# AdaLN-modulated mLSTM block followed by a gated feed-forward network

A Trainium2 kernel in raw Bass, and a series of changes to it. Each change is traced through the code, then its result is given.

The kernel normalizes eight 128-token tiles of `x`, transposes and modulates them, and runs four mLSTM heads in chunks of 128 tokens. An output projection, a second norm and a gated feed-forward part follow. For projections TensorE multiplies operands that are split into a high and a low float32r part (`hH`/`hL`, `wH`/`wL`), in three products that accumulate in one PSUM bank. SP streams weight units through the single buffer `raw`, ScalarE takes most high parts and evacuates banks, VectorE takes most low parts and does the arithmetic, and GpSimd carries a share of the elementwise work. All order between engines comes from explicit counts on semaphores such as `w_L`, `m_L`, `n_hn`, `og_n` and `kwpt`.

## The inputs

The reference program's inputs, by name, type and shape:

~~~text
x: float32 [1, 1024, 1024]
c: float32 [1, 1024]
ada_w: float32 [1, 1024, 6144]
ada_b: float32 [1, 6144]
ml_w_in: float32 [1, 1024, 3080]
ml_b_if: float32 [1, 8]
ml_norm_w: float32 [1, 1024]
ml_w_out: float32 [1, 1024, 1024]
gdn_w_in: float32 [0, 1024, 6176]
gdn_conv_w: float32 [0, 4, 4096]
gdn_a_log: float32 [0, 16]
gdn_dt_bias: float32 [0, 16]
gdn_norm_w: float32 [0, 128]
gdn_w_out: float32 [0, 2048, 1024]
ffn_w_gate_up: float32 [1, 1024, 5632]
ffn_w_down: float32 [1, 2816, 1024]
final_norm_w: float32 [1024]
~~~

## The kernel

This version passes the check below. Parts that the changes do not touch are left out, as marked.

~~~python
from contextlib import ExitStack
import concourse.bass as bass
from concourse import mybir
F32 = mybir.dt.float32
F32R = mybir.dt.float32r
ALU = mybir.AluOpType
ACT = mybir.ActivationFunctionType
P = 128
D = 1024
S = 1024
NT = S // P
KD = D // P
NH = 4
DK = 128
DV = 256
DFF = 2816
NF = DFF // P
NG = NF // 2
HALF = 512
UW = 2 * D
EPS = 1e-6
CAP = 15.0
MASKED = 1e30
U_HEAD = 3
U_OUT = U_HEAD * NH
U_FF = U_OUT + 4
NU = U_FF + 3 * NG
POOL_X = (2, 5)
GATE_ROWS = 36
def build(nc, x, c_col, ada_first, ada_first_b, ada_rest, ada_rest_b, w_units, w_gates, b_if, norm_w, final_w, out,
          scan_rows, mod_rows):
    with ExitStack() as ctx:
        base = (nc.sbuf_base + 63) // 64 * 64
        ctx.enter_context(nc.sbuf_tensor("arena", [P, (212800 - 64) // 4], F32))
        def at(name, shape, offset, dt=F32):
            return nc.alloc_sbuf_tensor_at(name, shape, dt, offset=base + offset)
        hH = at("hH", [P, KD, S], 0, F32R)
        hL = at("hL", [P, KD, S], 32768, F32R)
        xnT = at("xnT", [P, KD, S], 32768)
        wH = at("wH", [P, 3, UW], 65536, F32R)
# ... lines 41 to 70 left out
        E = at("E", [P, 2, P], Z0)
        PT = at("PT", [P, 2, P], Z0 + 1024)
# ... lines 73 to 78 left out
        C = at("C", [P, DV + 1], Z0 + 10240)
# ... lines 80 to 102 left out
        bcol15 = at("bcol15", [P, 1], Y0 + 1440)
        mp = at("mp", [P, NT], Y0 + 1472)
        sqj = at("sqj", [P, DV], Y0 + 1504, mybir.dt.bfloat16)
        tmp = at("tmp", [P, 2, DV], Z0 + 8192)
        T_, NL, NB, A_, DD, M_, SI, MR = range(8)
        def row(n, p0=0, p1=NH):
            return rows[p0:p1, n, :]
        ST = [ctx.enter_context(nc.psum_tensor(f"ST{i}", [P, HALF], F32)) for i in range(2)]
        O = [ctx.enter_context(nc.psum_tensor(f"O{i}", [P, HALF], F32)) for i in range(2)]
        OP = [ctx.enter_context(nc.psum_tensor(f"OP{i}", [P, HALF], F32)) for i in range(2)]
        DC = ctx.enter_context(nc.psum_tensor("DC", [P, HALF], F32))
        AD = ctx.enter_context(nc.psum_tensor("AD", [P, HALF], F32))
        QK_BANKS = [O[0], O[1], ST[0], ST[1]]
        Y_BANKS = [OP[0], OP[1], DC, AD]
        XT_BANKS = [ST[0], ST[1], O[0], O[1]]
        MOD_BANKS = [DC, AD]
        GU_BANKS = [O[0], O[1], ST[0], ST[1]]
        def sem(name):
            return ctx.enter_context(nc.semaphore(name))
        c_in, bif_in, wg_in, b1_in = sem("c_in"), sem("bif_in"), sem("wg_in"), sem("b1_in")
        ada0_in = [sem(f"ada0_in{i}") for i in range(4)]
        x_in = [sem(f"x_in{i}") for i in range(NT)]
        x2_in = [sem(f"x2_in{i}") for i in range(4)]
        raw_in = sem("raw_in")
        ada_in = [sem(f"ada_in{i}") for i in range(2)]
        brow_in, rows_out, bc_in, nw_in, mod_out = (sem("brow_in"), sem("rows_out"), sem("bc_in"), sem("nw_in"),
                                                     sem("mod_out"))
        sc2_in, sh2_in, g1_in, g2_in, fw_in = sem("sc2_in"), sem("sh2_in"), sem("g1_in"), sem("g2_in"), sem("fw_in")
        out_done = sem("out_done")
        const_0, const_ok, ones_ok, rows_set = sem("const_0"), sem("const_ok"), sem("ones_ok"), sem("rows_set")
        c_act = sem("c_act")
        b1_ok, acc0_ok, mod1_mm, mod1_ok = sem("b1_ok"), sem("acc0_ok"), sem("mod1_mm"), sem("mod1_ok")
        xT_ok = [sem(f"xT_ok{j}") for j in range(2)]
        n_hnp = sem("norm_scaled_pool")
        m_x, m_H, m_L, sc2_ok = sem("modulated"), sem("modulated_H"), sem("modulated_L"), sem("sc2_ok")
        n_ms, n_var, n_sd, n_rstd, n_hn, n_sh, n_tr, n_H, n_L = (
            sem(f"norm_{s}") for s in ("ms", "var", "sd", "rstd", "scaled", "shifted", "transposed", "H", "L"))
        w_H, w_L, w_scaled = sem("w_H"), sem("w_L"), sem("w_scaled")
        wg_zero, wg_H, wg_L, gates_mm = sem("wg_zero"), sem("wg_H"), sem("wg_L"), sem("gates_mm")
        b15_ok, g_act, g_dve, rT_mm, rT_cp, thr_ok = (sem("b15_ok"), sem("g_act"), sem("g_dve"), sem("rT_mm"),
                                                      sem("rT_cp"), sem("thr_ok"))
        qk_mm, qk_ev, v_mm, v_ev, v_one = sem("qk_mm"), sem("qk_ev"), sem("v_mm"), sem("v_ev"), sem("v_one")
        masked, e_ok, st_mm, kwpt, qs_ok = sem("masked"), sem("e_ok"), sem("st_mm"), sem("kwpt"), sem("qs_ok")
        op_mm, th_ok, gate_ok = sem("op_mm"), sem("th_ok"), sem("gate_ok")
        o_mm, dc_mm, c_ok = sem("o_mm"), sem("dc_mm"), sem("c_ok")
        den_ok, rden_ok, hc_ok, hms_ok, hg_ok = sem("den_ok"), sem("rden_ok"), sem("hc_ok"), sem("hms_ok"), sem("hg_ok")
# ... lines 149 to 155 left out
        def slot(k):
            return k % 3
        def unit_weights(k, width):
            return tuple(w[:, slot(k), :].rearrange("p (k n) -> p k n", n=width) for w in (wH, wL))
        def piece(t, i):
            return t[:, i * D:(i + 1) * D]
        def og_banks(t):
            return (O[0], DC) if t == 0 else (ST, O)[1 - t % 2]
        def four(v, t0):
            return v[:].rearrange("p (h t) -> p h t", t=NT)[:, :, t0:t0 + 4]
        block = ctx.enter_context(nc.Block())
        @block.sync
        def _(sp):
            def load_unit(u, first=False):
                if not first:
                    sp.wait_ge(w_L, u * 2)
                src = w_units[u] if isinstance(u, int) else w_units[bass.ds(u, 1), :, :].rearrange("a p n -> (a p) n")
                sp.dma_start(raw[:], src).then_inc(raw_in, 16)
            sp.dma_start(craw[:], c_col).then_inc(c_in, 16)
            def ada_first_tile(k):
                if k >= 4:
                    sp.wait_ge(acc0_ok, KD * (k - 3))
                sp.dma_start(ada0[:, k % 4], ada_first[k]).then_inc(ada0_in[k % 4], 16)
# ... lines 179 to 190 left out
            def ada_item(h, i, first):
                if not (first and i < 2):
                    sp.wait_ge(acc_ok, h * 16 + i - 1)
                sp.dma_start(ada[:, i % 2, :],
                               ada_rest[bass.ds(h * 16 + i, 1), :, :].rearrange("a p n -> (a p) n")
                               if not first else ada_rest[i]).then_inc(ada_in[i % 2], 16)
            def mod_store(n):
                sp.wait_ge(ad_ev, n + 1)
                sp.dma_start(mod_rows[bass.ds(n, 1), :] if not isinstance(n, int) else mod_rows[n:n + 1, :],
                             adarow[0:1, :]).then_inc(mod_out, 16)
            def ada_bias(h, half, first):
                if not (first and half == 0):
                    mod_store(h * 2 + half - 1)
                sp.dma_start(brow[0:1, :], ada_rest_b[bass.ds(h * 2 + half, 1), :] if not first
                               else ada_rest_b[half:half + 1, :]).then_inc(brow_in, 16)
            def head(h, first):
                load_unit(h * 3 + 3)
                if first:
                    sp.wait_ge(rows_out, 32)
                    m_src, s_src, n_src = scan_rows[0, 0:1, :], scan_rows[1, 0:1, :], norm_w[0:1, :]
                else:
                    sp.wait_ge(gate_ok, h * NT)
                    m_src, s_src = (scan_rows[i, bass.ds(h, 1), :] for i in range(2))
                    n_src = norm_w[bass.ds(h, 1), :]
                sp.dma_start(Mb[:], m_src.to_broadcast([P, S])).then_inc(bc_in, 16)
                sp.dma_start(sI[:], s_src.to_broadcast([P, S])).then_inc(bc_in, 16)
                sp.dma_start(nwb[:], n_src.to_broadcast([P, DV])).then_inc(nw_in, 16)
                ada_bias(h, 0, first)
                ada_item(h, 0, first)
                ada_item(h, 1, first)
                load_unit(h * 3 + 4)
                for i in range(2, 16):
                    ada_item(h, i, first)
                    if i == 12:
                        load_unit(h * 3 + 5)
                        ada_bias(h, 1, first)
# ... lines 227 to 247 left out
        def _(pool):
            nc.gpsimd.memset(ones[:], 1.0).then_inc(ones_ok, 1)
            nc.gpsimd.memset(ident[:], 0.0).then_inc(const_0, 1)
            nc.gpsimd.memset(maskb[:], 0.0).then_inc(const_0, 1)
            nc.gpsimd.memset(bcol[:], 0.0).then_inc(const_0, 1)
            pool.wait_ge(const_0, 3)
            nc.gpsimd.affine_select(out=ident[:], in_=ident[:], compare_op=ALU.not_equal, fill=1.0, base=0,
                                    pattern=[[-1, P]], channel_multiplier=1).then_inc(const_ok, 1)
            nc.gpsimd.affine_select(out=maskb[:], in_=maskb[:], compare_op=ALU.is_ge, fill=MASKED, base=0,
                                    pattern=[[1, P]], channel_multiplier=-1).then_inc(const_ok, 1)
            pool.dma_start(bcol[0:NH, :], b_if[0:NH, :]).then_inc(bif_in, 16)
            pool.dma_start(bcol[32:32 + NH, :], b_if[NH:2 * NH, :]).then_inc(bif_in, 16)
            for t in POOL_X:
                pool.wait_ge(n_rstd, t + 1)
                nc.gpsimd.tensor_scalar(xin[:, t, :], xin[:, t, :], rstd[:, t:t + 1], None,
                                        ALU.mult).then_inc(n_hnp, 1)
            pool.wait_ge(wg_in, 16)
            pool.wait_ge(wg_zero, 2)
            wgH, wgL = (w[:, 2, 0:KD * P].rearrange("p (k n) -> p k n", n=P)[:, :, 0:GATE_ROWS] for w in (wH, wL))
            nc.gpsimd.tensor_copy(wgH, wg_raw[:]).then_inc(wg_H, 1)
            pool.wait_ge(wg_H, 1)
            nc.gpsimd.tensor_tensor(wgL, wg_raw[:], wgH.bitcast(F32), ALU.subtract).then_inc(wg_L, 1)
            for k in range(1, KD):
                for half in range(2):
                    cols = slice(half * HALF, (half + 1) * HALF)
                    pool.wait_ge(m_H, 2 * k + half + 1)
                    if k == 1 and half == 0:
                        pool.wait_ge(m_L, 2)
                    nc.gpsimd.tensor_tensor(hL[:, k, cols], xnT[:, k, cols], hH[:, k, cols].bitcast(F32),
# ... lines 277 to 282 left out
            nc.gpsimd.memset(rows[0:NH, MR, 0:S:P], 0.0).then_inc(rows_set, 1)
            def head_norm(t):
                pool.wait_ge(h_rs, 2 * (t // 4) + 2)
                pool.wait_ge(hg_ok, (NH - 1) * NT + t + 1)
                hv = hg[:, t, :].rearrange("p (h v) -> p h v", h=NH)
                rs = hrs[:].rearrange("p (h t) -> p t h", t=NT)[:, t, :]
                nc.gpsimd.tensor_tensor(hv, hv, rs.unsqueeze(2).to_broadcast([P, NH, DV]),
                                        ALU.mult).then_inc(og_n[1], 1)
            def head(h, first, last=False):
                if first:
                    pool.wait_ge(g_act, 5)
                    pool.dma_start(scan_rows[1], row(SI)).then_inc(rows_out, 16)
                    pool.dma_start(scan_rows[0], row(M_)).then_inc(rows_out, 16)
                pool.wait_ge(bc_in, h * 32 + 32)
                mv = Mb[:].rearrange("p (c l) -> p c l", l=P)
                nc.gpsimd.tensor_tensor(mv, mv, maskb[:].unsqueeze(1).to_broadcast([P, NT, P]),
                                        ALU.add).then_inc(masked, 1)
                pool.wait_ge(qk_ev, h * 4 + 4)
                for c in range(NT + 1):
                    if 1 <= c < NT:
                        if c >= 2:
                            pool.wait_ge(o_mm, h * NT + c - 1)
                        elif not first:
                            pool.wait_ge(o_mm, h * NT)
                        nc.gpsimd.tensor_tensor(qs[:, c % 2, :], qT[:, c * P:(c + 1) * P],
                                                sI[:, c * P:(c + 1) * P], ALU.mult).then_inc(qs_ok, 1)
                    if 1 <= c:
                        pool.wait_ge(hc_ok, h * NT + c)
                        pool.wait_ge(gate_ok, h * NT + c)
                        dst = (hg[:, c - 1, 0:DV] if first else hg[:, c - 1, bass.ds(h * DV, DV)])
                        nc.gpsimd.tensor_tensor(dst, hc[:, (c - 1) % 2, :], gate[:, (c - 1) % 2, :],
                                                ALU.mult).then_inc(hg_ok, 1)
                    if last and c == 7:
                        head_norm(1)
            head(0, True)
            with pool.Fori(1, NH - 1) as h:
                head(h, False)
            head(NH - 1, False, True)
            pool.wait_ge(mod_out, 16 * 2)
            pool.dma_start(gb[:], mod_rows[0:2, :].rearrange("(o a) n -> o (a n)", o=1).to_broadcast([P, D])).then_inc(g1_in, 16)
            for t in range(3, NT, 2):
                head_norm(t)
            pool.wait_ge(mod_out, 16 * 2 * NH)
            pool.wait_ge(og_tr, 2 * NT)
            pool.dma_start(sh2[:], mod_rows[2:4, :].rearrange("(o a) n -> o (a n)", o=1).to_broadcast([P, D])).then_inc(sh2_in, 16)
            pool.dma_start(sc2[:], mod_rows[4:6, :].rearrange("(o a) n -> o (a n)", o=1).to_broadcast([P, D])).then_inc(sc2_in, 16)
            pool.wait_ge(sh2_in, 16)
            for t in range(NT):
                pool.wait_ge(n_hn, NT - len(POOL_X) + t + 1)
                nc.gpsimd.tensor_tensor(hn2[:, t % 2, :], hn2[:, t % 2, :], sh2[:], ALU.add).then_inc(n_sh, 1)
            pool.wait_ge(n_tr, 4 * NT)
            pool.dma_start(fw[:], final_w.to_broadcast([P, D])).then_inc(fw_in, 16)
            pool.wait_ge(y_g, 4 * NT)
            pool.dma_start(gb[:], mod_rows[6:8, :].rearrange("(o a) n -> o (a n)", o=1).to_broadcast([P, D])).then_inc(g2_in, 16)
            pool.wait_ge(g2_in, 16)
            def scale_down(u, g):
                pool.wait_ge(raw_in, u * 16 + 16)
                rv = raw[:].rearrange("p (f n) -> p f n", n=D)
                nc.gpsimd.tensor_tensor(rv, rv, gb[:].unsqueeze(1).to_broadcast([P, 2, D]),
                                        ALU.mult).then_inc(w_scaled, 1)
            scale_down(U_FF + 3, 0)
            with pool.Fori(1, NG - 1) as g:
# ... lines 345 to 347 left out
        def _(act):
            def split_H(u, k, free=None, pieces=(0, 1), down=None):
                for i in pieces:
                    if i == 0:
                        act.wait_ge(raw_in, u * 16 + 16)
# ... lines 353 to 359 left out
            def square(i, src):
                nc.scalar.activation(junk[:], src, ACT.Square, accum_out=ms[:, i:i + 1]).then_inc(n_ms, 1)
            def root(i):
                act.wait_ge(n_var, i + 1)
                nc.scalar.activation(sd[:, i:i + 1], var[:, i:i + 1], ACT.Sqrt).then_inc(n_sd, 1)
            def evac_xT(t, j):
                act.wait_ge(n_tr, 2 * t + j + 1)
                nc.scalar.copy(xnT[:, 4 * j:4 * j + 4, t * P:(t + 1) * P],
                               XT_BANKS[2 * (t % 2) + j][:].rearrange("p (k n) -> p k n", n=P)).then_inc(xT_ok[j], 1)
# ... lines 369 to 400 left out
            def evac_qk(h, i):
                act.wait_ge(qk_mm, h * 4 + i + 1)
                dst = (qT if i % 2 == 0 else kT)[:, (i // 2) * HALF:(i // 2 + 1) * HALF]
                nc.scalar.activation(dst, QK_BANKS[i][:], ACT.Copy,
                                     scale=1.0 if i % 2 == 0 else float(DK) ** -0.5).then_inc(qk_ev, 1)
            def gates_scalar():
                act.wait_ge(b15_ok, 1)
# ... lines 408 to 415 left out
            def head_root(b):
                act.wait_ge(h_var, b + 1)
                nc.scalar.activation(four(hsd, 4 * b), four(hvar, 4 * b), ACT.Sqrt).then_inc(h_sd, 1)
            def og_high(t):
                for j in range(2):
                    act.wait_ge(og_tr, 2 * t + j + 1)
                    nc.scalar.copy(hH[:, 4 * j:4 * j + 4, t * P:(t + 1) * P],
                                   og_banks(t)[j][:].rearrange("p (k n) -> p k n", n=P)).then_inc(og_H, 1)
# ... lines 424 to 496 left out
            def square_x2(t):
                act.wait_ge(y_ev, 3 * NT + t + 1)
                act.wait_ge(n_ms, NT + t)
                square(NT + t, x2[:, t, :])
                root(NT + t)
            square_x2(0)
            for t in range(NT):
                if t + 1 < NT:
                    square_x2(t + 1)
                for j in range(2):
                    act.wait_ge(n_tr, 2 * (NT + t) + j + 1)
                    nc.scalar.copy(hH[:, 4 * j:4 * j + 4, t * P:(t + 1) * P],
                                   ST[j][:].rearrange("p (k n) -> p k n", n=P)).then_inc(n_H, 1)
            def silu(f_count, half):
                n = f_count * 2 + half
# ... lines 512 to 553 left out
        def _(dve):
            def split_L(u, k, pieces=(0, 1)):
                for i in pieces:
                    dve.wait_ge(w_H, u * 2 + i + 1)
                    nc.vector.tensor_tensor(piece(wL[:, slot(k), :], i), piece(raw, i),
                                            piece(wH[:, slot(k), :], i).bitcast(F32), ALU.subtract).then_inc(w_L, 1)
            for w in (wH, wL):
                nc.vector.memset(w[:, 2, 0:KD * P].bitcast(F32), 0.0).then_inc(wg_zero, 1)
            def sum1(k, r0, r1):
                for r in range(r0, r1):
                    if r == 0:
                        dve.wait_ge(ada0_in[k % 4], 16 * (k // 4 + 1))
                        if k >= 2:
                            dve.wait_ge(mod1_mm, k - 1)
                        nc.vector.tensor_scalar(acc0[:, k % 2, :], ada0[:, k % 4, 0, :], cact[:, 0:1], None,
                                                ALU.mult).then_inc(acc0_ok, 1)
                    else:
                        dve.wait_ge(acc0_ok, k * KD + r)
                        nc.vector.scalar_tensor_tensor(acc0[:, k % 2, :], ada0[:, k % 4, r, :], cact[:, r:r + 1],
                                                       acc0[:, k % 2, :], ALU.mult, ALU.add).then_inc(acc0_ok, 1)
            def mod_column(k):
                dve.wait_ge(mod1_mm, k + 1)
                if k == 0:
                    dve.wait_ge(b1_ok, 1)
                cols = slice(2 * k, 2 * k + 2)
                nc.vector.tensor_tensor(mod1[:, cols], MOD_BANKS[k % 2][:, cols], b1[:, cols],
                                        ALU.add).then_inc(mod1_ok, 1)
            def variance(i):
                dve.wait_ge(n_ms, i + 1)
                nc.vector.tensor_scalar(var[:, i:i + 1], ms[:, i:i + 1], 1.0 / D, EPS, ALU.mult,
                                        ALU.add).then_inc(n_var, 1)
            def inverse(i):
                dve.wait_ge(n_sd, i + 1)
                nc.vector.reciprocal(rstd[:, i:i + 1], sd[:, i:i + 1]).then_inc(n_rstd, 1)
                dve.wait_ge(n_rstd, i + 1)
            def low(t):
                for j in range(2):
                    dve.wait_ge(n_H, 2 * t + j + 1)
                    cols = slice(t * P, (t + 1) * P)
                    nc.vector.tensor_tensor(hL[:, 4 * j:4 * j + 4, cols], ST[j][:].rearrange("p (k n) -> p k n", n=P),
                                            hH[:, 4 * j:4 * j + 4, cols].bitcast(F32), ALU.subtract).then_inc(n_L, 1)
            def norm1(t):
                inverse(t)
                if t not in POOL_X:
                    nc.vector.tensor_scalar(xin[:, t, :], xin[:, t, :], rstd[:, t:t + 1], None,
                                            ALU.mult).then_inc(n_hn, 1)
            def evac_xT(t):
                dve.wait_ge(n_tr, 2 * t + 2)
# ... lines 602 to 609 left out
            for t in range(NT + 1):
# ... lines 611 to 616 left out
                if t == NT - 1:
# ... lines 618 to 620 left out
                    dve.wait_ge(c_act, 1)
                    sum1(0, 0, 2)
            sum1(0, 2, KD)
            mod_column(0)
            split_L(0, 0, pieces=(0,))
            sum1(1, 0, 2)
            low1(0, 0)
            low1(0, 1)
            sum1(1, 2, KD)
            mod_column(1)
            split_L(0, 0, pieces=(1,))
            sum1(2, 0, KD)
            mod_column(2)
            sum1(3, 0, KD)
            sum1(4, 0, KD)
            for k in range(3, KD):
                mod_column(k)
                if k + 2 < KD:
                    sum1(k + 2, 0, KD)
            dve.wait_ge(bif_in, 32)
            nc.vector.tensor_scalar(bcol15[:], bcol[:], 1.0 / CAP, None, ALU.mult).then_inc(b15_ok, 1)
            split_L(1, 1)
            def gates_rows():
                dve.wait_ge(g_act, 4)
                dve.wait_ge(rows_set, 4)
                nc.vector.tensor_tensor_scan(row(NB), row(MR), row(NL), 0.0, ALU.mult, ALU.add).then_inc(g_dve, 1)
                dve.wait_ge(g_dve, 1)
                nc.vector.scalar_tensor_tensor(row(A_), row(T_), CAP, row(NB), ALU.mult, ALU.add).then_inc(g_dve, 1)
                nc.vector.tensor_scalar(rows[0:NH, DD, P:S:P], rows[0:NH, NB, P - 1:S - 1:P], -1.0, None,
                                        ALU.mult).then_inc(g_dve, 1)
                dve.wait_ge(g_dve, 3)
                nc.vector.tensor_tensor_scan(row(M_), row(DD), row(A_), 0.0, ALU.add, ALU.max).then_inc(g_dve, 1)
# ... lines 653 to 668 left out
            def mod_row(n):
                dve.wait_ge(ad_mm, n + 1)
                if not (isinstance(n, int) and n == 0):
                    dve.wait_ge(mod_out, n * 16)
                nc.vector.tensor_copy(adarow[0:1, :], AD[0:1, :]).then_inc(ad_ev, 1)
            def head_var(b):
                dve.wait_ge(hms_ok, (NH - 1) * NT + 4 * b + 4)
                nc.vector.tensor_scalar(four(hvar, 4 * b), four(hms, 4 * b), 1.0 / DV, EPS, ALU.mult,
                                        ALU.add).then_inc(h_var, 1)
            def head_rstd(b):
                dve.wait_ge(h_sd, b + 1)
                nc.vector.reciprocal(four(hsd, 4 * b), four(hsd, 4 * b)).then_inc(h_rs, 1)
                dve.wait_ge(h_rs, 2 * b + 1)
                nc.vector.tensor_scalar(four(hrs, 4 * b), four(hsd, 4 * b), 0.5, None, ALU.mult).then_inc(h_rs, 1)
            def head_norm(t):
                dve.wait_ge(h_rs, 2 * (t // 4) + 2)
                dve.wait_ge(hg_ok, (NH - 1) * NT + t + 1)
                hv = hg[:, t, :].rearrange("p (h v) -> p h v", h=NH)
                rs = hrs[:].rearrange("p (h t) -> p t h", t=NT)[:, t, :]
                nc.vector.tensor_tensor(hv, hv, rs.unsqueeze(2).to_broadcast([P, NH, DV]), ALU.mult).then_inc(og_n[0], 1)
            def og_low(t):
                for j in range(2):
                    dve.wait_ge(og_H, 2 * t + j + 1)
                    cols = slice(t * P, (t + 1) * P)
                    nc.vector.tensor_tensor(hL[:, 4 * j:4 * j + 4, cols],
                                            og_banks(t)[j][:].rearrange("p (k n) -> p k n", n=P),
                                            hH[:, 4 * j:4 * j + 4, cols].bitcast(F32), ALU.subtract).then_inc(og_L, 1)
            def head(h, first, last=False):
# ... lines 697 to 707 left out
                def weighted(c):
# ... lines 709 to 718 left out
                    nc.vector.tensor_tensor(PT[:, c % 2, :], ST[c % 2][:, 0:P], E[:, c % 2, :],
                                            ALU.mult).then_inc(kwpt, 1)
                def state(c):
                    dve.wait_ge(dc_mm, h * (NT - 1) + c + 1)
# ... lines 723 to 731 left out
                def divide(c):
# ... lines 733 to 749 left out
                    nc.vector.tensor_scalar(hc[:, c % 2, :], O[c % 2][:, 0:DV], rden[:, c % 2:c % 2 + 1], None,
                                            ALU.mult).then_inc(hc_ok, 1)
                def gating(c):
                    n = h * NT + c
# ... lines 754 to 760 left out
                    nc.vector.scalar_tensor_tensor(gate[:, c % 2, :], th[:, c % 2, :], 1.0, nwb[:], ALU.add,
                                                   ALU.mult).then_inc(gate_ok, 1)
                def ada_item(i):
                    n = h * 16 + i
                    dve.wait_ge(ada_in[i % 2], h * 128 + (i // 2) * 16 + 16)
                    k = i % KD
                    if not (first and i == 0):
                        dve.wait_ge(acc_ok, n)
                    if k == 0:
                        if not (first and i == 0):
                            dve.wait_ge(ad_mm, h * 2 + i // KD)
                        nc.vector.tensor_scalar(acc[:], ada[:, i % 2, :], cact[:, 0:1], None,
                                                ALU.mult).then_inc(acc_ok, 1)
                    else:
                        nc.vector.scalar_tensor_tensor(acc[:], ada[:, i % 2, :], cact[:, k:k + 1], acc[:],
                                                       ALU.mult, ALU.add).then_inc(acc_ok, 1)
                for c in range(NT + 1):
                    if 1 <= c < NT:
# ... lines 779 to 784 left out
                    if c == 5:
                        mod_row(h * 2)
                    if c < NT:
                        ada_item(2 * c)
                        ada_item(2 * c + 1)
                    if c in (2, 4):
                        split_L(h * 3 + 4, 1, pieces=(c // 2 - 1,))
                    if last:
                        if c == 5:
                            head_var(0)
                        if c == 6:
                            head_rstd(0)
                            head_norm(0)
                        if c == 7:
                            head_norm(2)
                if last:
                    og_low(0)
            head(0, True)
            with dve.Fori(1, NH - 1) as h:
                head(h, False)
            head(NH - 1, False, True)
            def y_tile(n):
                j, t = divmod(n, NT)
                if n == 0:
                    dve.wait_ge(g1_in, 16)
                    dve.wait_ge(hg_ok, NH * NT)
                if j == 0 and t % 2 == 0:
                    dve.wait_ge(x2_in[t // 2], 16)
                dve.wait_ge(y_mm, n + 1)
                if n >= 2:
                    dve.wait_ge(y_ev, n - 1)
                nc.vector.tensor_tensor(tmp[:, n % 2, :], Y_BANKS[n % 4][:, 0:DV], gb[:, j * DV:(j + 1) * DV],
                                        ALU.mult).then_inc(y_g, 1)
                dve.wait_ge(y_g, n + 1)
                cols = slice(j * DV, (j + 1) * DV)
                nc.vector.tensor_tensor(x2[:, t, cols], x2[:, t, cols], tmp[:, n % 2, :], ALU.add).then_inc(y_ev, 1)
            head_var(1)
            og_low(1)
            mod_row(2 * NH - 1)
            head_rstd(1)
            y_tile(0)
            for t in range(2, NT):
                if t % 2 == 0 and t + 2 < NT:
                    head_norm(t + 2)
                og_low(t)
                y_tile(t - 1)
                if t == 5:
                    split_L(U_OUT + 2, 2)
            y_tile(NT - 1)
            split_L(U_OUT + 3, 0)
            for n in range(NT, 2 * NT):
                y_tile(n)
            split_L(U_FF, 1)
            dve.wait_ge(sc2_in, 16)
            nc.vector.tensor_scalar(sc2[:], sc2[:], 1.0, None, ALU.add).then_inc(sc2_ok, 1)
            for n in range(2 * NT, 3 * NT):
                y_tile(n)
            split_L(U_FF + 1, 2)
            dve.wait_ge(sc2_ok, 1)
            for t in range(NT + 2):
                if t < NT:
                    y_tile(3 * NT + t)
                if 1 <= t <= NT:
                    variance(NT + t - 1)
# ... lines 849 to 852 left out
                    nc.vector.scalar_tensor_tensor(hn2[:, (t - 1) % 2, :], x2[:, t - 1, :], rstd[:, i:i + 1], sc2[:],
                                                   ALU.mult, ALU.mult).then_inc(n_hn, 1)
                if t >= 2:
                    low(t - 2)
            def product(f_count, f, half):
# ... lines 858 to 862 left out
                nc.vector.tensor_tensor(stage[:, f, half * HALF:(half + 1) * HALF], sg[:, half, :],
                                        GU_BANKS[2 * half + 1][:], ALU.mult).then_inc(st_ok, 1)
            def act_low(f_count, f, half):
                n = f_count * 2 + half
# ... lines 867 to 870 left out
            def add_down(g, first, lo, hi):
                for n in range(lo, hi):
# ... lines 873 to 875 left out
                    nc.vector.tensor_tensor(x2[:, t, cols], x2[:, t, cols], Y_BANKS[n % 4][:],
                                            ALU.add).then_inc(d_ev, 1)
            split_L(U_FF + 2, 0)
            for half in range(2):
                product(0, 0, half)
# ... lines 881 to 909 left out
            def finish(t):
# ... lines 911 to 914 left out
                dve.wait_ge(n_rstd, i + 1)
                nc.vector.scalar_tensor_tensor(x2[:, t, :], x2[:, t, :], rstd[:, i:i + 1], fw[:], ALU.mult,
                                               ALU.mult).then_inc(f_out, 1)
            for t in range(NT):
                add_down(NG - 1, False, 2 * t, 2 * t + 2)
# ... lines 920 to 924 left out
        def _(pe):
            def three(out_ap, lhs, rhs, k0, n, last):
                for i, (a, b) in enumerate(((0, 0), (0, 1), (1, 0))):
                    ins = nc.tensor.matmul(out_ap, lhs[a], rhs[b], start=(n == 0 and i == 0), stop=(last and i == 2))
                return ins
            def project(out_ap, lhs, rhs):
                for k in range(KD):
                    ins = three(out_ap, lhs(k), rhs(k), k, k, k == KD - 1)
                return ins
            def h_cols(half):
                return lambda k: tuple(h[:, k, half * HALF:(half + 1) * HALF] for h in (hH, hL))
            def h_tile(t):
                return lambda k: tuple(h[:, k, t * P:(t + 1) * P] for h in (hH, hL))
            def transposes2(t):
                pe.wait_ge(n_sh, t + 1)
                for j in range(2):
                    if t:
                        pe.wait_ge(n_L, 2 * (t - 1) + j + 1)
                    for k in range(4):
                        ins = nc.tensor.transpose(ST[j][:, k * P:(k + 1) * P],
                                                  hn2[:, t % 2, (4 * j + k) * P:(4 * j + k + 1) * P], ident[:])
                    ins.then_inc(n_tr, 1)
            def mod_columns(k):
                pe.wait_ge(acc0_ok, KD * (k + 1))
                for m in range(2):
                    ins = nc.tensor.matmul(MOD_BANKS[k % 2][:, 2 * k + m:2 * k + m + 1],
                                           acc0[:, k % 2, m * P:(m + 1) * P], ones[:, 0:1], start=True, stop=True)
                ins.then_inc(mod1_mm, 1)
            def start():
                pe.wait_ge(const_ok, 2)
                for t in range(NT):
                    if t in POOL_X:
                        pe.wait_ge(n_hnp, POOL_X.index(t) + 1)
                    else:
                        pe.wait_ge(n_hn, t + 1 - sum(i < t for i in POOL_X))
                    for j in range(2):
                        if t >= 2:
                            pe.wait_ge(xT_ok[j], t - 1)
                        for k in range(4):
                            ins = nc.tensor.transpose(XT_BANKS[2 * (t % 2) + j][:, k * P:(k + 1) * P],
                                                      xin[:, t, (4 * j + k) * P:(4 * j + k + 1) * P], ident[:])
                        ins.then_inc(n_tr, 1)
                pe.wait_ge(ones_ok, 1)
                mod_columns(0)
                pe.wait_ge(wg_L, 1)
                wg = [w[:, 2, 0:KD * P].rearrange("p (k n) -> p k n", n=P) for w in (wH, wL)]
                ws = unit_weights(0, 2 * DK)
                for k in range(KD):
                    if k % 4 == 0:
                        pe.wait_ge(w_L, k // 4 + 1)
                    if 0 < k < KD - 1:
                        mod_columns(k + 1)
                    for half in range(2):
                        pe.wait_ge(m_L, 2 * k + half + 1)
                        hs = h_cols(half)(k)
                        last = k == KD - 1
                        for m in range(2):
                            ins = three(QK_BANKS[2 * half + m][:], tuple(w[:, k, m * DK:(m + 1) * DK] for w in ws),
                                        hs, k, k, last)
                            if last:
                                ins.then_inc(qk_mm, 1)
                        ins = three(OP[half][:], tuple(w[:, k, :] for w in wg), hs, k, k, last)
                        if last:
                            ins.then_inc(gates_mm, 1)
                        if k == 0 and half == 0:
                            mod_columns(1)
            def qk(h, i):
                ws = unit_weights(0, 2 * DK)
                m = i % 2
                project(QK_BANKS[i][:], lambda k: tuple(w[:, k, m * DK:(m + 1) * DK] for w in ws),
                        h_cols(i // 2)).then_inc(qk_mm, 1)
            def row_transposes():
                pe.wait_ge(g_dve, 7)
                for c in range(NT):
                    ins = nc.tensor.transpose(AD[:, c * GATE_ROWS:(c + 1) * GATE_ROWS],
                                              rows[0:GATE_ROWS, A_, c * P:(c + 1) * P],
                                              ident[0:GATE_ROWS, 0:GATE_ROWS])
                ins.then_inc(rT_mm, 1)
            def ada_row(n):
                pe.wait_ge(acc_ok, n * KD + KD)
                pe.wait_ge(brow_in, n * 16 + 16)
                if isinstance(n, int) and n == 0:
                    pe.wait_ge(rT_cp, 2)
                else:
                    pe.wait_ge(ad_ev, n)
                nc.tensor.matmul(AD[0:1, :], ones[:, 0:1], acc[:], start=True, stop=False)
                nc.tensor.matmul(AD[0:1, :], ones[0:1, 0:1], brow[0:1, :], start=False, stop=True).then_inc(ad_mm, 1)
            def out_transposes(t):
                pe.wait_ge(og_n[t % 2], t // 2 + 1)
                for j in range(2):
                    if t == 0:
                        pe.wait_ge(*((hc_ok, NH * NT - 1), (c_ok, NH * (NT - 1)))[j])
                    elif t == 1:
                        pe.wait_ge(kwpt, NH * NT)
                    elif t == 2 and j == 1:
                        pe.wait_ge(hc_ok, NH * NT)
                    else:
                        pe.wait_ge(og_L, 2 * (t - 2) + j + 1)
                    for k in range(4):
# ... lines 1024 to 1026 left out
            def head(h, first, last=False):
                if first:
                    start()
                else:
                    pe.wait_ge(w_L, h * 6 + 2)
                    pe.wait_ge(hc_ok, h * NT)
                    pe.wait_ge(kwpt, h * NT)
                    for i in range(4):
                        qk(h, i)
                    ada_row(h * 2 - 1)
                pe.wait_ge(w_L, h * 6 + 4)
                wv = unit_weights(1, DV)
                for t in range(NT):
                    if t >= 2:
                        pe.wait_ge(v_ev, h * NT + t - 1)
                    elif first:
                        pe.wait_ge(g_act, t + 1)
                    else:
                        pe.wait_ge(th_ok, h * NT - 1 + t)
                    project(OP[t % 2][:, 0:DV], h_tile(t),
                            lambda k: tuple(w[:, k, :] for w in wv)).then_inc(v_mm, 1)
                    if first and t == 3:
                        row_transposes()
                pe.wait_ge(qk_ev, h * 4 + 4)
                if first:
                    pe.wait_ge(v_one, 1)
                pe.wait_ge(w_L, h * 6 + 6)
                wo = unit_weights(2, DV)
                for c in range(NT):
                    n = h * NT + c
                    toks = slice(c * P, (c + 1) * P)
                    if c >= 2:
                        pe.wait_ge(kwpt, n - 1)
                    nc.tensor.matmul(ST[c % 2][:, 0:P], kT[:, toks], qT[:, toks], start=True, stop=True)
                    nc.tensor.transpose(ST[c % 2][:, P:2 * P], kT[:, toks], ident[:]).then_inc(st_mm, 1)
                    if c >= 2:
                        pe.wait_ge(th_ok, n - 1)
                    else:
                        pe.wait_ge(v_ev, h * NT + NT - 1 + c)
                    project(OP[c % 2][:, 0:DV], h_tile(c),
                            lambda k: tuple(w[:, k, :] for w in wo)).then_inc(op_mm, 1)
                    if c == 4:
                        ada_row(h * 2)
                    if c == NT - 1 and last:
                        out_transposes(0)
                    pe.wait_ge(kwpt, n + 1)
                    if c == 0:
                        pe.wait_ge(v_ev, h * NT + NT)
                    if c >= 2:
                        pe.wait_ge(hc_ok, n - 1)
                    if c:
                        pe.wait_ge(qs_ok, h * (NT - 1) + c)
                        pe.wait_ge(c_ok, h * (NT - 1) + c)
                        nc.tensor.matmul(O[c % 2][:, 0:DV + 1], qs[:, c % 2, :], C[:], start=True, stop=False)
                    nc.tensor.matmul(O[c % 2][:, 0:DV + 1], PT[:, c % 2, :], va[:, c, :], start=(c == 0),
                                     stop=True).then_inc(o_mm, 1)
                    if c < NT - 1:
                        nc.tensor.matmul(DC[:, 0:DV + 1], kw[:, c % 2, :], va[:, c, :], start=True,
                                         stop=True).then_inc(dc_mm, 1)
# ... lines 1086 to 1088 left out
            head(NH - 1, False, True)
            def y_tile(n):
                j, t = divmod(n, NT)
                if t == 0:
                    pe.wait_ge(w_L, 2 * (U_OUT + j) + 2)
                if j == 0:
                    pe.wait_ge(og_L, 2 * t + 2)
                if n >= 4:
                    pe.wait_ge(y_g, n - 3)
                else:
                    pe.wait_ge((th_ok, th_ok, c_ok, ad_ev)[n], (NH * NT, NH * NT, NH * (NT - 1), 2 * NH)[n])
                ws = unit_weights(j % 3, DV)
                project(Y_BANKS[n % 4][:, 0:DV], h_tile(t), lambda k: tuple(w[:, k, :] for w in ws)).then_inc(y_mm, 1)
# ... lines 1102 to 1158 left out
def kernel(x, c, ada_w, ada_b, ml_w_in, ml_b_if, ml_norm_w, ml_w_out, gdn_w_in, gdn_conv_w, gdn_a_log, gdn_dt_bias,
# ... lines 1160 to 1163 left out
    def tiled(w):
        return np.asarray(w).reshape(-1, P, w.shape[1]).transpose(1, 0, 2)
# ... lines 1166 to 1172 left out
    def gu(f):
        return np.concatenate([tiled(gate_up[:, n * DFF + f * P:n * DFF + (f + 1) * P]) for n in range(2)], 2)
# ... lines 1175 to 1203 left out
    args = [nc.dram_tensor(n, a.shape, mybir.dt.from_np(a.dtype), kind="ExternalInput").ap()
            for n, a in arrays.items()]
    args.append(nc.dram_tensor("out", (NT, P, D), F32, kind="ExternalOutput").ap())
    args.append(nc.dram_tensor("scan_rows", (2, NH, S), F32, kind="Internal").ap())
    args.append(nc.dram_tensor("mod_rows", (8, HALF), F32, kind="Internal").ap())
# ... lines 1209 to 1212 left out
~~~

## The check

Each version is built for the chip and then run in the instruction-level simulator with its race detector on. The run must end, and the outputs must be finite and agree with the reference within bounds. A version can fail by a data race (a PSUM bank conflict among them), a semaphore race, a deadlock, NaN or inf, wrong values, a read of memory that it has not written, or a refusal by the build. The simulator fills memory that was never written with NaN and refuses most reads of bytes that still belong to an earlier tile.

## Change 1, to the kernel above

~~~diff
--- before.py
+++ after.py
@@ -632,8 +632,12 @@
             sum1(2, 0, KD)
             mod_column(2)
             sum1(3, 0, KD)
-            sum1(4, 0, KD)
-            for k in range(3, KD):
+            split_L(0, 0, pieces=(1,))
+            sum1(4, 0, 4)
+            mod_column(3)
+            sum1(4, 4, KD)
+            sum1(5, 0, KD)
+            for k in range(4, KD):
                 mod_column(k)
                 if k + 2 < KD:
                     sum1(k + 2, 0, KD)
@@ -794,9 +798,6 @@
                             head_var(0)
                         if c == 6:
                             head_rstd(0)
-                            head_norm(0)
-                        if c == 7:
-                            head_norm(2)
                 if last:
                     og_low(0)
             head(0, True)
~~~

The change inserts `split_L(0, 0, pieces=(1,))` after `sum1(3, 0, KD)`, reorders `sum1(4)`, `mod_column(3)` and `sum1(5)`, and removes `head_norm(0)` and `head_norm(2)` from the last head. Two things are to be checked: whether every `w_L` increment stands for one distinct piece, split while `raw` holds its unit, and whether `og_n[0]` reaches the counts that `out_transposes` awaits.

`raw` holds one unit. `split_L(0, 0, pieces=(0,))` raises `w_L` to 1, and the call after `mod_column(1)`, with `pieces=(1,)`, raises it to 2. `load_unit` for unit 1 waits for `w_L` >= 1 * 2 and then sends that unit over all 2048 columns of `raw`. The inserted `split_L(0, 0, pieces=(1,))` runs after `sum1(2, 0, KD)`, `mod_column(2)` and `sum1(3, 0, KD)`. Its only wait, `w_H` >= 2, was met by the earlier call.

So VectorE reads `piece(raw, 1)`, columns 1024 to 2047, a second time, when count 2 has already released SP. The DMA may write those columns under the read: a data race on `raw`. The third increment of `w_L` stands for no new piece.

On `og_n[0]`, VectorE's first remaining call is `head_norm(4)`, behind `og_low(0)`. That waits for `og_H`, `og_high(0)` waits for `og_tr`, and `out_transposes(0)` waits for `og_n[0]` >= 1, which is still 0. This circle is a second fault, a deadlock in the last head. Unit 1 is one of head 0's units and is loaded long before the last head, so the race is met first.

Verdict: it fails with a data race.

Result: the version failed with a data race.

~~~text
RaceCondition: Single-core race (core 0)
WRITE(raw_54) without proper synchronization with prior op READ(raw_54) which is DVE instruction #71, but this WRITE is only synchronized with DVE instructions through #70. The current op is SDMA packets on HWDGE queue of SP (qSPDynamicHW) engines 0,1,2,3,4,5,6,7,8,9,10,11,12,13,14,15 (#20 on engine 0).
Prior Instruction I-1798 : DVE TensorTensor wait:S[w_H]>=2 out=[dt.float32r@wL_53_set+1024:[[6144, 128], [1, 1024]]] in=[dt.float32@raw_54_set+1024:[[2048, 128], [1, 1024]], dt.float32@wH_52_set+1024:[[6144, 128], [1, 1024]]] op=AluOpType.subtract  update:S[w_L]++1
[cut]
~~~

## Change 2, to the kernel above

~~~diff
--- before.py
+++ after.py
@@ -953,10 +953,7 @@
             def start():
                 pe.wait_ge(const_ok, 2)
                 for t in range(NT):
-                    if t in POOL_X:
-                        pe.wait_ge(n_hnp, POOL_X.index(t) + 1)
-                    else:
-                        pe.wait_ge(n_hn, t + 1 - sum(i < t for i in POOL_X))
+                    pe.wait_ge(n_hn, t + 1)
                     for j in range(2):
                         if t >= 2:
                             pe.wait_ge(xT_ok[j], t - 1)
~~~

The change replaces TensorE's separate waits on `n_hnp` and `n_hn` in `start` with a single wait for `n_hn` to reach `t + 1` for every tile. Two things are to be checked: whether that `n_hn` count implies that GpSimd has scaled `xin[:, t, :]` for each `t` in `POOL_X`, and whether `n_hn` can reach `t + 1` for all `NT` tiles before those transposes.

`norm1(t)` raises `n_hn` only where `t not in POOL_X`, so its increments stand for tiles 0, 1, 3, 4, 6 and 7. For tile 2 it ends with `inverse(2)`, which raises `n_rstd` to 3 and lets GpSimd scale `xin[:, 2, :]` in place, counted on `n_hnp`. TensorE at `t == 2` now waits for `n_hn` >= 3, and the third increment comes from `norm1(3)`. That call waits for `n_sd` >= 4 and `n_rstd` >= 4, neither of which GpSimd raises. TensorE's other wait, `xT_ok[j]` >= 1, concerns the bank of tile 0. TensorE can therefore transpose `xin[:, 2, :]` while GpSimd is still writing it, which is a data race.

Eight tiles ask for counts up to 8, and `norm1` supplies six. Tile 6 needs a seventh, which VectorE gives only at the `hn2` scaling. That lies beyond `mod_column(0)`, which waits for `mod1_mm` >= 1, raised by `mod_columns(0)` after TensorE's tile loop. This circle is a second fault, a deadlock; tile 2's transposes come before it.

Verdict: it fails with a data race.

Result: the version failed with a data race.

~~~text
RaceCondition: Single-core race (core 0)
READ(xin_66) without proper synchronization with prior op WRITE(xin_66) which is Pool instruction #14, but this READ is only synchronized with Pool instructions through #11.
Prior Instruction I-462 :  PL TensorScalarPtr wait:S[norm_rstd]>=3 out=[dt.float32@xin_66_set+2048:[[8192, 128], [1, 1024]]] in=[dt.float32@xin_66_set+2048:[[8192, 128], [1, 1024]], dt.float32@rstd_100_set+2:[[24, 128], [1, 1]]] op0=AluOpType.mult reverse0=False op1=AluOpType.bypass reverse1=False apply_transpose=False is_tensor_scalar_addr=False is_scalar_tensor_tensor=False is_tensor_tensor_scan=False negate_second_output=False  update:S[norm_scaled_pool]++1
[cut]
~~~

## Change 3, to the kernel above

~~~diff
--- before.py
+++ after.py
@@ -133,7 +133,6 @@
         c_act = sem("c_act")
         b1_ok, acc0_ok, mod1_mm, mod1_ok = sem("b1_ok"), sem("acc0_ok"), sem("mod1_mm"), sem("mod1_ok")
         xT_ok = [sem(f"xT_ok{j}") for j in range(2)]
-        n_hnp = sem("norm_scaled_pool")
         m_x, m_H, m_L, sc2_ok = sem("modulated"), sem("modulated_H"), sem("modulated_L"), sem("sc2_ok")
         n_ms, n_var, n_sd, n_rstd, n_hn, n_sh, n_tr, n_H, n_L = (
             sem(f"norm_{s}") for s in ("ms", "var", "sd", "rstd", "scaled", "shifted", "transposed", "H", "L"))
@@ -259,8 +258,9 @@
             pool.dma_start(bcol[32:32 + NH, :], b_if[NH:2 * NH, :]).then_inc(bif_in, 16)
             for t in POOL_X:
                 pool.wait_ge(n_rstd, t + 1)
+                pool.wait_ge(n_hn, t)
                 nc.gpsimd.tensor_scalar(xin[:, t, :], xin[:, t, :], rstd[:, t:t + 1], None,
-                                        ALU.mult).then_inc(n_hnp, 1)
+                                        ALU.mult).then_inc(n_hn, 1)
             pool.wait_ge(wg_in, 16)
             pool.wait_ge(wg_zero, 2)
             wgH, wgL = (w[:, 2, 0:KD * P].rearrange("p (k n) -> p k n", n=P)[:, :, 0:GATE_ROWS] for w in (wH, wL))
@@ -328,7 +328,7 @@
             pool.dma_start(sc2[:], mod_rows[4:6, :].rearrange("(o a) n -> o (a n)", o=1).to_broadcast([P, D])).then_inc(sc2_in, 16)
             pool.wait_ge(sh2_in, 16)
             for t in range(NT):
-                pool.wait_ge(n_hn, NT - len(POOL_X) + t + 1)
+                pool.wait_ge(n_hn, NT + t + 1)
                 nc.gpsimd.tensor_tensor(hn2[:, t % 2, :], hn2[:, t % 2, :], sh2[:], ALU.add).then_inc(n_sh, 1)
             pool.wait_ge(n_tr, 4 * NT)
             pool.dma_start(fw[:], final_w.to_broadcast([P, D])).then_inc(fw_in, 16)
@@ -953,10 +953,7 @@
             def start():
                 pe.wait_ge(const_ok, 2)
                 for t in range(NT):
-                    if t in POOL_X:
-                        pe.wait_ge(n_hnp, POOL_X.index(t) + 1)
-                    else:
-                        pe.wait_ge(n_hn, t + 1 - sum(i < t for i in POOL_X))
+                    pe.wait_ge(n_hn, t + 1)
                     for j in range(2):
                         if t >= 2:
                             pe.wait_ge(xT_ok[j], t - 1)
~~~

The change drops `n_hnp`, makes GpSimd wait for and increment `n_hn` when scaling its `POOL_X` tiles, and adjusts the TensorE and GpSimd thresholds on `n_hn`. Two things are to be checked: whether GpSimd's wait for `NT + t + 1` implies that `hn2[:, t % 2, :]` is written, and whether `n_hn` at `t + 1` implies that `xin[:, t, :]` is scaled, whichever engine raised the count.

`norm1` raises `n_hn` six times and GpSimd now raises it twice, so the `xin` phase gives eight increments in all. After them VectorE adds one for each `hn2` tile, in tile order, and the Trainium skill's PSUM page states that its queue is strict FIFO. A count of `NT + t + 1` therefore needs t + 1 of the `hn2` increments, in whatever order the first eight came. GpSimd's wait before adding `sh2` holds.

Tiles 0 and 1 bring `n_hn` to 2. GpSimd then waits for `n_rstd` >= 3 and `n_hn` >= 2, scales `xin[:, 2, :]` and increments. VectorE passes `inverse(2)` and goes on to `norm1(3)`, which waits for `n_sd` >= 4 and `n_rstd` >= 4, neither raised by GpSimd, and increments too. The line `pool.wait_ge(n_hn, t)` holds back GpSimd but not VectorE.

From count 2, two increments on different engines are thus open at once. If tile 3's lands first, TensorE's wait for 3 passes with tile 2 unfinished. Either engine can satisfy that wait, which is a semaphore race. Tile 5's wait for 6 is exposed to `norm1(6)` in the same manner, later.

Verdict: it fails with a semaphore race.

Result: the version failed with a semaphore race.

~~~text
SemaphoreRace: PE (I-3528) waits for semaphore $153 norm_scaled >= 3, which can be met by Pool (I-463) (incremented it to 3) and also by DVE (I-1683) (incremented it to 4): on hardware the wait may pass after either.
~~~

## Change 4, to the kernel above

~~~diff
--- before.py
+++ after.py
@@ -25,7 +25,7 @@
 U_OUT = U_HEAD * NH
 U_FF = U_OUT + 4
 NU = U_FF + 3 * NG
-POOL_X = (2, 5)
+POOL_X = ()
 GATE_ROWS = 36
 def build(nc, x, c_col, ada_first, ada_first_b, ada_rest, ada_rest_b, w_units, w_gates, b_if, norm_w, final_w, out,
           scan_rows, mod_rows):
@@ -112,7 +112,7 @@
         OP = [ctx.enter_context(nc.psum_tensor(f"OP{i}", [P, HALF], F32)) for i in range(2)]
         DC = ctx.enter_context(nc.psum_tensor("DC", [P, HALF], F32))
         AD = ctx.enter_context(nc.psum_tensor("AD", [P, HALF], F32))
-        QK_BANKS = [O[0], O[1], ST[0], ST[1]]
+        QK_BANKS = [O[0], ST[0], ST[1], O[1]]
         Y_BANKS = [OP[0], OP[1], DC, AD]
         XT_BANKS = [ST[0], ST[1], O[0], O[1]]
         MOD_BANKS = [DC, AD]
~~~

The change empties `POOL_X`, so that VectorE scales every tile of `xin`, and reorders `QK_BANKS` to `O[0], ST[0], ST[1], O[1]`. Two things are to be checked: whether every wait on `n_hn` or `n_hnp` matches the increments made with `POOL_X` empty, and whether each bank in `QK_BANKS` has been read out before its first `project` or `three` write and is evacuated before its reuse.

With `POOL_X` empty GpSimd's scaling loop makes no trips, and `t not in POOL_X` is true for all tiles, so `norm1` raises `n_hn` eight times in tile order. TensorE always takes the `else` branch, where the sum is 0, and waits for t + 1. GpSimd's later wait becomes 8 + t + 1, the increment of `hn2` tile t. `n_hnp` is awaited only under `if t in POOL_X`. Every wait matches.

`QK_BANKS` still names four distinct banks, and `three`, `project` and `evac_qk` use the same index. The kernel above passes the check and first writes `O[0]` and `O[1]`, tile 7's transpose banks, at `m_L` >= 1, so their read-out precedes that wait. Of the four, `ST[0]` alone moves to an earlier wait, from `m_L` >= 2 to `m_L` >= 1. `xT_ok[j]` >= t - 1 is trusted to free the bank of tile t - 2, which holds because each half is read out in tile order, so tile 6's `ST[0]` is read out before tile 7's `O[0]` and is free too.

The chunk loop writes `ST` and `O` only after `qk_ev` >= h * 4 + 4. All four `qk` calls of each later head follow `hc_ok` and `kwpt` >= h * NT, so their bank order does not matter.

Verdict: it passes the check.

Result: the version passed the check.
